# A change to a kernel

A Trainium2 kernel in raw Bass. Each change is traced through the code before it is run; then its result is given, and at the end why.

## The inputs

From the reference program:

~~~python
D_MODEL = 1024
BATCH = 1
SEQ = 256
DEPTH = 1
N_MIXERS = 4
CHUNK = 64
CONV_K = 5
PLE_DIM = 256
GDN_QK_HEADS = 8
GDN_V_HEADS = 16
GDN_HEAD_DIM = 128
GDN_KEY_WIDTH = GDN_QK_HEADS * GDN_HEAD_DIM
GDN_VAL_WIDTH = GDN_V_HEADS * GDN_HEAD_DIM
GDN_CONV_CH = 2 * GDN_KEY_WIDTH + GDN_VAL_WIDTH
GDN_IN = GDN_CONV_CH + GDN_VAL_WIDTH + 4 * GDN_V_HEADS
M2_D_INNER = 2 * D_MODEL
M2_HEAD_DIM = 64
M2_HEADS = M2_D_INNER // M2_HEAD_DIM
M2_GROUPS = 4
M2_HEADS_PER_GROUP = M2_HEADS // M2_GROUPS
M2_STATE = 128
M2_CONV_CH = M2_D_INNER + 2 * M2_GROUPS * M2_STATE
M2_IN = M2_D_INNER + M2_CONV_CH + 2 * M2_HEADS
HG_EXPAND = 128
HG_HEADS = D_MODEL // HG_EXPAND
HG_WIDTH = HG_HEADS * HG_EXPAND
HG_IN = 5 * HG_WIDTH
GLA_HEADS = 4
GLA_KEY_WIDTH = D_MODEL // 2
GLA_VAL_WIDTH = D_MODEL
GLA_K = GLA_KEY_WIDTH // GLA_HEADS
GLA_V = GLA_VAL_WIDTH // GLA_HEADS
GLA_GATE_RANK = 16
GLA_GATE_TEMP = 16.0
GLA_IN = 2 * GLA_KEY_WIDTH + 2 * GLA_VAL_WIDTH + 2 * GLA_GATE_RANK
def setup_inputs(seed=0):
    out = dict(first_inputs(seed))
    for name, value in second_inputs(seed + 1).items():
        if name != "x":
            out[name + "_2"] = value
    return out
def setup_inputs(seed=0):
    import zlib
    import numpy as np
    out = dict(_drawn_inputs(seed))
    spreads = {}
    factors = {'gdn_norm_w': 2.805,
     'moe_b_group': 8.0,
     'moe_b_router': 4.663,
     'e_norm_2': 2.729,
     'e_g_head_2': 4.725,
     'e_s_pool_2': 5.519,
     'o_norm_2': 3.845,
     'o_g_kv_2': 8.0,
     'o_g_q_2': 8.0,
     'o_g_k_2': 8.0}
    for name, (base, spread) in spreads.items():
        noise = np.random.default_rng([zlib.crc32(name.encode()), seed]).standard_normal(out[name].shape)
        drawn = base * np.exp(spread * noise) if base else spread * noise
        out[name] = jnp.asarray(drawn.astype(out[name].dtype))
    for name, factor in factors.items():
        out[name] = (out[name] * factor).astype(out[name].dtype)
    return out
~~~

## The kernel

This version passes the check below. Parts that the changes do not touch are left out, as marked.

~~~python
import numpy as np
import concourse.bass as bass
from concourse import mybir
F32 = mybir.dt.float32
ALU = mybir.AluOpType
ACT = mybir.ActivationFunctionType
AX, AXY = mybir.AxisListType.X, mybir.AxisListType.XY
P = 128
T = 256
NT = T // P
D = 1024
KT = D // P
UC = 256
QKH, VH, HD = 8, 16, 128
REP = VH // QKH
TAPS = 5
# ... lines 17 to 20 left out
CH, CD = 16, 64
IH, IDIM = 4, 64
CAP = 32
GRP = 4
# ... lines 25 to 28 left out
RING = (15, 14, 13, 12, 11, 10, 4, 5, 9, 8, 7, 6, 16, 17, 0, 1, 2, 3, 18, 19)
# ... lines 30 to 34 left out
NSLOT = 20
# ... lines 36 to 54 left out
        self.sem, self.base, self.step, self.n = sem, base, step, 0
    def up(self):
        self.n += self.step
        return self.sem, self.step
# ... lines 59 to 67 left out
    def of(self, engine, name, step=1):
# ... lines 69 to 79 left out
def constants():
# ... lines 81 to 83 left out
    half = P // 2
# ... lines 85 to 96 left out
        back = t[None, :] - t[:, None]
# ... lines 98 to 129 left out
class Build:
    def __init__(self, nc, ins, out):
# ... lines 132 to 136 left out
        self.ps = nc.alloc_psum_tensor("ps", [P, 8, 512], F32)
        self.slots = nc.alloc_sbuf_tensor("slots", [P, 6, KT, UC], F32)
# ... lines 139 to 141 left out
        self.bias_rows = nc.dram_tensor("bias_rows", (CH, 2 * T), F32, kind="Internal").ap()
        self.x = nc.alloc_sbuf_tensor("x", [P, NT, D], F32)
        self.xt = nc.alloc_sbuf_tensor("xt", [P, KT, T], F32)
# ... lines 145 to 166 left out
    def bank(self, b, n=512, at=0):
        return self.ps[:, b, at:at + n]
    def four(self, b):
        return self.bank(b).rearrange("p (n j) -> p n j", n=4)
    def two(self, b, n=512):
        return self.bank(b, n).rearrange("p (n t) -> p n t", n=2)
# ... lines 173 to 191 left out
        M, groups, done = self.nc.tensor, 4 // halves, []
# ... lines 193 to 208 left out
        M = self.nc.tensor
# ... lines 210 to 218 left out
    def turn_scalar(self, dst, ktiles, banks, turned, kept, scale=None):
        A, n = self.nc.scalar, len(banks)
# ... lines 221 to 230 left out
        al, g, new = self.alloc, Place(), self.signals.of
# ... lines 232 to 234 left out
        g.egc, g.neg = (al(n, [P, 2, 2, VH]) for n in ("egc", "neg"))
# ... lines 236 to 263 left out
        g.cn, g.vv = al("cn", [P, 4, T]), al("vv", [P, 2, T])
# ... lines 265 to 272 left out
        g.step = ((0, 0), (1, 0), (1, 1), (0, 1))
# ... lines 274 to 301 left out
        g.cleared2, g.masked, g.blank = (new("POOL", n) for n in ("w_cleared", "level_masked", "blank_made"))
# ... lines 303 to 369 left out
    def gdn_tensor(self, g):
        M, c, bank, ps = self.nc.tensor, self.c, self.bank, self.ps
        ident, hx, hq = c["ident"], g.halves, g.quarters
# ... lines 373 to 519 left out
        def turn_out(h):
            M.wait_ge(*g.o_scaled(h + 1))
            if h + 3 < QKH:
                M.wait_ge(*g.sums_kept(h + 4))
            else:
                M.wait_ge(*(g.v_kept(h + 2) if h + 2 <= QKH else self.y_made(2 * (QKH - 1))))
            for cc in range(2):
                for v in range(REP):
                    q = M.transpose(bank(2, P, (cc * 2 + v) * P), g.os[:, cc, v, :], ident)
            q.then_inc(*g.o_turned.up())
# ... lines 530 to 534 left out
        for half in range(2):
# ... lines 536 to 565 left out
        for part in range(2):
# ... lines 567 to 578 left out
        for part in range(2):
            project_half(1, 1, part)
        for part in range(2):
# ... lines 582 to 697 left out
        M, s, t = self.nc.tensor, OUT_SLOTS[0][cg], part // 2
# ... lines 699 to 710 left out
        M, s = self.nc.tensor, OUT_SLOTS[1][cg]
# ... lines 712 to 720 left out
    def gdn_scalar(self, g):
        A, bank, two, col, ps, hx = self.nc.scalar, self.bank, self.two, self.col, self.ps, g.halves
# ... lines 723 to 729 left out
        def unfold(row, b):
            src = bank(b, T).rearrange("p (c x i) -> p c x i", c=2, x=2)
# ... lines 732 to 763 left out
        def cross(h):
# ... lines 765 to 767 left out
            for x in range(2):
                for a in range(2):
                    p, w = g.quarters[2 * x + a], a ^ x
                    src = bank(4, 256).rearrange("p (c z i) -> p c z i", c=2, z=4)[p, :, 2 * w:2 * w + 2]
                    q = A.activation(g.W[h % 3][p, :, 2 * w:2 * w + 2, 32 * (1 - a):32 * (2 - a)], src, ACT.Copy,
                                     scale=-1.0)
# ... lines 774 to 778 left out
        def scale_keys(h, n):
# ... lines 780 to 784 left out
            for v in range(REP):
                q = A.activation(g.kk[h % 2][:, n, v, :], g.ktm[:, cc, :], ACT.Copy,
                                 scale=g.rates[:, h, cc, 2 + w, v:v + 1])
            q.then_inc(*g.kk_made.up())
        def decay_state(h, n):
            cc, w = g.step[n]
            A.wait_ge(*g.s_kept(3 * h + n))
            for x in range(2):
                for v in range(REP):
                    q = A.activation(g.Sd[:, w ^ x, v, :], g.S[:, w ^ x, v, :], ACT.Copy,
                                     scale=g.eg[:, x, cc, w ^ x, 2 * h + v:2 * h + v + 1])
            q.then_inc(*g.s_decayed.up())
        def silu(h):
            A.wait_ge(*g.qk_conv(2 * h + 2))
            if h > 2:
                A.wait_ge(*g.reads(3 * (h - 3) + 3))
            for cc in range(2):
                q = A.activation(g.cv[h % 3][:, :, cc * P:(cc + 1) * P].rearrange("p z (x i) -> p z x i", x=2),
                                 self.chunks(g.cn[:, 0:2], cc), ACT.Silu)
            q.then_inc(*g.qk_silu.up())
# ... lines 805 to 841 left out
        def keep_v(h):
            A.wait_ge(*g.v_turned(h + 1))
            A.wait_ge(*g.norms(h + 1))
            for cc in range(2):
                q = A.activation(g.vtm[h % 2][:, cc].rearrange("p v e -> p (v e)"), bank(2, 256, cc * 256), ACT.Copy,
                                 scale=g.invk[:, h, cc:cc + 1])
# ... lines 848 to 873 left out
        def keep_out(h):
            A.wait_ge(*g.o_turned(h + 1))
            src = bank(2).rearrange("p (c v x i) -> p c v x i", c=2, v=REP, x=2)
            y = self.yt[:, 2 * h:2 * h + 2, :]
            for cc in range(2):
                A.activation(self.chunks(y, cc), src[:, cc], ACT.Copy, scale=g.nw[:, 0:1]).then_inc(
                    *self.y_made.up())
# ... lines 881 to 967 left out
    def gdn_vector(self, g):
        V, bank, ps, hx, c = self.nc.vector, self.bank, self.ps, g.halves, self.c
# ... lines 970 to 983 left out
        def conv(h, pair, tap):
# ... lines 985 to 989 left out
            for s in (2 * pair, 2 * pair + 1):
                src, w = g.raw[:, s, tap:tap + T], g.cw[:, h, s * TAPS + tap:s * TAPS + tap + 1]
# ... lines 992 to 1077 left out
        def out(h, n):
            cc, w = g.step[n]
            V.wait_ge(*g.avs(4 * h + n + 1))
            o, src = g.o[h % 2][:, cc].rearrange("p v e -> p (v e)"), bank(7, 256, 256)
# ... lines 1082 to 1215 left out
        al, g, new = self.alloc, Place(), self.signals.of
# ... lines 1217 to 1221 left out
        g.lg = al("lg", [P, NT, NG])
# ... lines 1223 to 1231 left out
        g.pt, g.lnf = al("pt", [P, 2, T]), al("lnf", [P, 2, 2, KT])
# ... lines 1233 to 1243 left out
        g.half = lambda b: self.bank(b).rearrange("p (k s) -> p k s", k=KT // 2)
# ... lines 1245 to 1335 left out
    def moe_tensor(self, g):
        M, bank, c = self.nc.tensor, self.bank, self.c
        FT, NG = HID // P, GROUPS + EXPERTS
        def turn_raw(u):
            t, k0, n, b, added = g.raw_units[u]
# ... lines 1341 to 1346 left out
        def route(u):
            t, k0, n, b, added = g.raw_units[u]
# ... lines 1349 to 1392 left out
        M, bank = self.nc.tensor, self.bank
# ... lines 1394 to 1405 left out
    def hidden_tensor(self, g, i):
        M, bank, c, FT = self.nc.tensor, self.bank, self.c, HID // P
        for half in range(2):
            slots = self.step_slots(i, half)
# ... lines 1410 to 1438 left out
    def step_slots(self, i, j):
        slots = [RING[(12 * i + 4 * j + e) % NSLOT] for e in range(GRP)]
# ... lines 1441 to 1443 left out
    def down(self, g, i):
        M, FT = self.nc.tensor, HID // P
        slots = self.step_slots(i, 2)
# ... lines 1447 to 1463 left out
        M = self.nc.tensor
# ... lines 1465 to 1473 left out
    def moe_scalar(self, g):
        A = self.nc.scalar
        A.preload_act_table_set("natural_log_exp_and_others")
        def keep_raw(u):
            t, k0, n, b, added = g.raw_units[u]
# ... lines 1479 to 1481 left out
        def scale_rows(t):
            A.wait_ge(*g.nm_made(t + 1))
            A.wait_ge(*g.raw_turned(2 + 3 * t))
            A.activation(self.x[:, t], self.x[:, t], ACT.Identity, scale=g.stats[:, t, 25:26],
                         bias=g.nm[:, t:t + 1]).then_inc(*g.scaled.up())
# ... lines 1487 to 1499 left out
        for k in range(4):
            q = A.activation(g.xg[:, k], self.bank(0, P, k * P), ACT.Identity, scale=g.lnf[:, 0, 0, k:k + 1],
                             bias=g.lnf[:, 0, 1, k:k + 1])
        q.then_inc(*g.xg_a.up())
    def hidden_scalar(self, g, i):
        A = self.nc.scalar
# ... lines 1506 to 1519 left out
        A = self.nc.scalar
# ... lines 1521 to 1525 left out
        M = self.nc.tensor
# ... lines 1527 to 1532 left out
    def norm_scalar(self, g, row, t):
        A, var = self.nc.scalar, g.stats[:, t, 25:26]
        n = 2 * row + t + 1
        A.wait_ge(*g.var(n))
        A.activation(var, var, ACT.Ln, bias=self.col(1)).then_inc(*g.var_ln.up())
        A.wait_ge(*g.var_ln(n))
        A.activation(var, var, ACT.Exp, scale=-0.5).then_inc(*g.var_exp.up())
    def norm_kept_scalar(self, g, row, t, bank):
        A = self.nc.scalar
        A.wait_ge(*g.route_in(3))
        A.wait_ge(*g.turned(2 * t + 1))
        for k in range(4):
            q = A.activation(self.xt[:, k, t * P:(t + 1) * P], self.bank(bank, P, k * P), ACT.Identity,
                             scale=g.lnf[:, row, 0, k:k + 1], bias=g.lnf[:, row, 1, k:k + 1])
        q.then_inc(*g.xt_kept.up())
    def norm_kept_vector(self, g, row, t, bank):
        V = self.nc.vector
# ... lines 1550 to 1556 left out
        V, st = self.nc.vector, g.stats
# ... lines 1558 to 1563 left out
        V, st, x = self.nc.vector, g.stats, self.x[:, t]
# ... lines 1565 to 1567 left out
        V, x, w, b = self.nc.vector, self.x[:, t], g.rows[:, 0], g.rows[:, 1]
# ... lines 1569 to 1579 left out
    def moe_vector(self, g):
        V, c, bank, m = self.nc.vector, self.c, self.bank, g.m
        NG = GROUPS + EXPERTS
        def v(q):
            q.then_inc(*g.step.up())
            V.wait_ge(*g.step.last())
# ... lines 1586 to 1630 left out
        lg, g1, e1, e2, o1, o2 = g.lg, g.g1, g.e1, g.e2, g.o1, g.o2
# ... lines 1632 to 1686 left out
    def hidden_vector(self, g, i):
        V, bank = self.nc.vector, self.bank
# ... lines 1689 to 1698 left out
        V.wait_ge(*g.silu(i + 1))
# ... lines 1700 to 1702 left out
        if i + 1 < STEPS:
            V.wait_ge(*g.gathered(i + 2))
            V.tensor_copy(g.xg[:, 4:8], g.half(1)).then_inc(*g.xg_v.up())
    def high_out(self, g, i):
        V = self.nc.vector
# ... lines 1708 to 1722 left out
        M, FT, bank = self.nc.tensor, HID // P, self.bank
# ... lines 1724 to 1755 left out
    def spill_scalar(self, g):
        A, FT = self.nc.scalar, HID // P
        for j in range(KT // 2):
            A.wait_ge(*g.spill_x_turned(j + 1))
            A.activation(self.xt[:, 2 * j:2 * j + 2, :], self.two(j), ACT.Copy).then_inc(*g.spill_x_kept.up())
# ... lines 1761 to 1771 left out
        V = self.nc.vector
# ... lines 1773 to 1806 left out
    def moe_end_vector(self, g):
        V = self.nc.vector
        V.wait_ge(g.spill_over.sem, 1)
        def add(t):
            V.wait_ge(*(g.scattered(STEPS) if t else g.first_half(1)))
            x = self.x[:, t].rearrange("p (a n) -> p a n", a=2)
            V.scalar_tensor_tensor(x, x, ALPHA, self.ps[:, 4 + 2 * t:6 + 2 * t], ALU.mult, ALU.add).then_inc(
# ... lines 1814 to 1826 left out
        al, g, new = self.alloc, Place(), self.signals.of
# ... lines 1828 to 1844 left out
        M, n2 = self.nc.tensor, self.norm2
# ... lines 1846 to 1875 left out
        M = self.nc.tensor
# ... lines 1877 to 1882 left out
    def embed_scalar(self, g):
        A = self.nc.scalar
        def gate(cg):
            A.wait_ge(*g.projected[cg])
            A.activation(g.sg[:, cg], self.bank(4 + cg).rearrange("p (t n) -> p t n", t=NT), ACT.Sigmoid).then_inc(
                *g.gates.up())
# ... lines 1889 to 1912 left out
        V = self.nc.vector
# ... lines 1914 to 1924 left out
        al, g, new = self.alloc, Place(), self.signals.of
# ... lines 1926 to 1937 left out
        g.diag, g.rrow, g.gf = al("diag", [P, NT, P]), al("rrow", [P, T]), al("gf", [P, T])
# ... lines 1939 to 1967 left out
    def even_sync(self, g):
# ... lines 1969 to 1972 left out
        SP.dma_start(self.slots[:, 4].rearrange("p a b -> p (a b)")[:, 0:n], I["c_pool"]).then_inc(
# ... lines 1974 to 1977 left out
        SP.dma_start(g.bif[:, :], I["e_b_if_2"].to_broadcast([P, 2 * AH])).then_inc(*g.loaded.up())
# ... lines 1979 to 1990 left out
    def even_tensor(self, g):
        M, c, bank = self.nc.tensor, self.c, self.bank
        g.qk_done = [self.first_unit]
        for i in range(2):
            for s in range(4):
                if (i, s) == (0, 0):
                    M.wait_ge(*g.diag_made(1))
# ... lines 1998 to 2000 left out
                    q.then_inc(*g.r_spread.up())
                    continue
                if i > 0:
                    M.wait_ge(*g.raw_made(s + 1))
# ... lines 2005 to 2024 left out
        M.wait_ge(*g.raw_made(8))
# ... lines 2026 to 2037 left out
        M.wait_ge(*g.silu(2))
# ... lines 2039 to 2069 left out
        def pool(i):
            b = i % 2
            if i >= 2:
                M.wait_ge(*g.p_kept(i - 1))
# ... lines 2074 to 2078 left out
        def mix(i):
            b = i % 2
            M.wait_ge(*g.p_kept(i + 1))
# ... lines 2082 to 2142 left out
        M = self.nc.tensor
# ... lines 2144 to 2150 left out
        M, done = self.nc.tensor, []
# ... lines 2152 to 2162 left out
    def even_scalar(self, g):
        A, bank = self.nc.scalar, self.bank
        r = self.rms[:, 8:8 + NT]
        A.wait_ge(*g.sums_made(1))
        A.activation(r, r, ACT.Ln, scale=1.0 / D, bias=self.col(0)).then_inc(*g.st_ln.up())
        A.wait_ge(*g.st_ln(1))
        A.activation(r, r, ACT.Exp, scale=-0.5).then_inc(*g.st_exp.up())
        A.wait_ge(*g.r_spread(1))
        A.activation(g.rrow[:, :], bank(5, T), ACT.Copy).then_inc(*g.rrow_kept.up())
        A.wait_ge(*g.gates_f(1))
        A.activation(g.gf[0:2 * AH, :], self.ps[0:2 * AH, 4, 0:T], ACT.Copy).then_inc(*g.gf_kept.up())
        A.wait_ge(*g.abs_made(1))
        A.activation(g.l2[:, :, :], g.l2[:, :, :], ACT.Exp, scale=-1.0).then_inc(*g.abs_exp.up())
        A.wait_ge(*g.abs_exp(1))
        A.activation(g.l2[:, :, :], g.l2[:, :, :], ACT.Ln, bias=1.0).then_inc(*g.soft_ln.up())
        for i in range(2):
            A.wait_ge(*g.convolved(8 * i + 8))
            o = g.qk[:, 8 * i:8 * i + 8, :]
            A.activation(o, o, ACT.Silu).then_inc(*g.silu.up())
        for cg in range(4):
            A.wait_ge(*g.projected[cg])
            for t in range(NT):
                q = A.activation(g.pj[:, 0, t, cg * UC:(cg + 1) * UC], bank(cg, UC, t * UC), ACT.Copy,
                                 scale=r[:, t:t + 1])
# ... lines 2187 to 2197 left out
        for n in range(4, 20):
# ... lines 2199 to 2202 left out
            for t in range(NT):
                q = A.activation(dst[:, t], bank(i % 4, UC, t * UC), ACT.Silu if i < 8 else ACT.Copy,
                                 scale=r[:, t:t + 1])
# ... lines 2206 to 2229 left out
        A.activation(g.mm[:, 5], g.mm[:, 5], ACT.Ln, scale=1.0 / AD, bias=self.col(0)).then_inc(*g.h_ln.up())
        A.wait_ge(*g.h_ln(1))
        A.activation(g.mm[:, 5], g.mm[:, 5], ACT.Exp, scale=-0.5).then_inc(*g.h_exp.up())
# ... lines 2233 to 2242 left out
    def even_vector(self, g):
        V, c, bank = self.nc.vector, self.c, self.bank
        def v(q):
            q.then_inc(*g.step.up())
            V.wait_ge(*g.step.last())
# ... lines 2248 to 2254 left out
            q = V.tensor_scalar(g.diag[:, t], c["ident"], r[:, t:t + 1], None, ALU.mult)
        q.then_inc(*g.diag_made.up())
        V.wait_ge(*g.raw_clear(1))
        V.wait_ge(*g.loaded(5))
        V.wait_ge(*g.rrow_kept(1))
        fg = g.gt[:, :, AH:2 * AH]
        for i in range(2):
# ... lines 2262 to 2264 left out
            for s in range(4):
# ... lines 2266 to 2268 left out
                V.tensor_tensor(g.raw[:, 2 * s:2 * s + 2, 3:3 + T], bank(s).rearrange("p (n t) -> p n t", n=2),
                                g.rrow[:, :].unsqueeze(1).to_broadcast([P, 2, T]), ALU.mult).then_inc(*g.raw_made.up())
                V.wait_ge(*g.raw_made(4 * i + s + 1))
                for tap in range(4):
                    for n in range(2):
                        j = 2 * s + n
                        o, src = g.qk[:, 8 * i + j, :], g.raw[:, j, tap:tap + T]
                        if tap == 0:
                            V.tensor_scalar(o, src, g.cws[:, j, 0:1], None, ALU.mult).then_inc(*g.tap.up())
                        else:
                            V.wait_ge(*g.tap(24 * i + 6 * s + 2 * (tap - 1) + n + 1))
                            V.scalar_tensor_tensor(o, src, g.cws[:, j, tap:tap + 1], o, ALU.mult, ALU.add).then_inc(
# ... lines 2281 to 2294 left out
        V.tensor_copy(g.ab[:, :, :, :], g.ai[:, :, :].unsqueeze(3).to_broadcast([P, NT, AH, P])).then_inc(
# ... lines 2296 to 2298 left out
        for t in range(NT):
# ... lines 2300 to 2308 left out
            for h in range(AH):
                src = bank(4 + h // 2, T, (h % 2) * T) if t == 1 else bank(6, P, h * P)
# ... lines 2311 to 2315 left out
            V.reciprocal(mm[:, 4, t], mm[:, 4, t]).then_inc(*g.w_made.up())
# ... lines 2317 to 2325 left out
        for i in range(4):
            V.wait_ge(*(g.mix_done if i == 3 else g.mixed(i + 1)))
            cols = g.pj[:, 2, :, i * UC:(i + 1) * UC]
            V.tensor_tensor(cols, cols, bank(2 + i % 2).rearrange("p (t n) -> p t n", t=NT), ALU.mult).then_inc(
# ... lines 2330 to 2337 left out
        for i in range(4):
            V.wait_ge(*g.out_done[i])
            cols = self.x[:, :, i * UC:(i + 1) * UC]
            V.tensor_tensor(cols, cols, bank(i).rearrange("p (t n) -> p t n", t=NT), ALU.add).then_inc(
                *self.even_added.up())
    def odd(self):
        al, g, new = self.alloc, Place(), self.signals.of
        self.top = 0
        g.late_at = al("late", [P, const_map("late")[1]])
# ... lines 2347 to 2355 stand in the diff
        g.s4, g.rl, g.work, g.best = al("s4", [P, 4]), al("rl", [P, IH, T]), al("work", [P, T]), al("best", [P, 8])
        g.mask, g.sh, g.qn = al("mask", [P, NT, T]), al("sh", [P, NT, CH]), al("qn", [P, NT, CH])
        g.lgs = [al(f"lg{n}", [P, 4, T]) for n in range(2)]
        g.pt = al("weights", [P, 4, NT, P])
        g.mx, g.dn = al("mx", [P, NT, CH]), al("dn", [P, NT, CH])
        g.fcol = lambda at: (lambda k: g.feat[:, at + k:at + k + 1])
        g.late = self.c["late"].rearrange("p (t s) -> p t s", t=NT)
        g.pairs = ((5, 7), (4, 6))
# ... lines 2364 to 2387 stand in the diff
        self.odd_tensor(g)
        self.odd_scalar(g)
        self.odd_vector(g)
        self.odd_gpsimd(g)
        for i in range(4):
            cols = slice(i * UC, (i + 1) * UC)
            self.nc.sync.wait_ge(*g.added(i + 1))
            self.nc.sync.dma_start(self.out.rearrange("a (n p) d -> p (a n) d", p=P)[:, :, cols],
                                   self.x[:, :, cols]).then_inc(*self.stored.up())
        self.nc.sync.wait_ge(*self.stored(4))
    def odd_sync(self, g):
# ... lines 2399 to 2402 left out
        for t in range(NT):
            src = bass.AP(self.bias_rows.tensor, P, [[1, P], [2 * T, CH], [1, (t + 1) * P]])
            SP.dma_start(g.tb[t][:, :, :], src).then_inc(*g.bias_in.up())
# ... lines 2406 to 2410 left out
    def odd_tensor(self, g):
        M, c, bank = self.nc.tensor, self.c, self.bank
# ... lines 2413 to 2425 left out
        M.matmul(self.ps[0:CH, 7, :], g.rb[:, :], c["onehot"][0:BUCKETS, :], start=True, stop=True).then_inc(
# ... lines 2427 to 2435 left out
        M.wait_ge(*g.diag_made(1))
        for t in range(NT):
            q = M.matmul(bank(0, P, t * P), c["ones"], g.diag[:, t], start=True, stop=True, skip_group_check=True)
        q.then_inc(*g.r_spread.up())
# ... lines 2440 to 2445 left out
        M.wait_ge(*g.kit_made(1))
        M.wait_ge(*g.c_kept(1))
        M.wait_ge(*g.bias_kept(1))
        for t in range(NT):
            S = (t + 1) * P
# ... lines 2451 to 2455 left out
        g.q_done, g.z_done, g.out_done = [], [], []
        def queries(i):
            M.wait_ge(*self.arrived[i](self.multiplied[i].n + 1))
            if i > 1:
                M.wait_ge(*g.q_kept(i - 1))
            for n in range(2):
                for k in range(KT):
                    q = M.matmul(bank(2 + i % 2, T, n * T), self.slots[:, i, k, n * P:(n + 1) * P], self.xt[:, k, :],
# ... lines 2464 to 2466 left out
        def query_sums(i):
            M.wait_ge(*g.q_kept(i + 1))
            for n in range(2):
                for t in range(NT):
                    q = M.matmul(bank(6, 2, t * CH + 4 * i + 2 * n), g.q_squares[:, 2 * i + n, t * P:(t + 1) * P],
                                 c["columns"][:, 6:8], start=True, stop=True, skip_group_check=True)
            q.then_inc(*g.q_sums.up())
        def expand(s, t):
            w = self.slots[:, s].rearrange("p a b -> p (a b)").rearrange("p (f n) -> p f n", f=2)
            b0 = 2 * (s - 4) + 4 * t
            for b in range(2):
                for f in range(2):
                    m = M.matmul(bank(b0 + b), g.ckt[:, f, t * P:(t + 1) * P],
                                 w[:, f, b * 512:(b + 1) * 512], start=(f == 0), stop=(f == 1),
# ... lines 2481 to 2493 stand in the diff
        def logits(n):
            t, i = n // 4, n % 4
            S = (t + 1) * P
            if n == 0:
                M.wait_ge(*g.q_kept(4))
                M.wait_ge(*g.k_kept(4))
            else:
                M.wait_ge(*g.biased(n))
            for j in range(4):
                h = 4 * i + j
                r = slice(CD * (h % 2), CD * (h % 2) + CD)
                q = M.matmul(bank(h % 2, S, (j // 2) * S), g.qT[r, h // 2, t * P:(t + 1) * P],
                             g.kT[r, h // 2, 0:S], start=True, stop=True, skip_group_check=True)
# ... lines 2507 to 2513 stand in the diff
                M.wait_ge(*g.expand_kept(4))
            for j in range(4):
                for s in range(t + 1):
                    q = M.transpose(bank(2 + j // 2, P, ((j % 2) * 2 + s) * P), lg[:, j, s * P:(s + 1) * P],
                                    c["ident"])
            q.then_inc(*g.p_turned.up())
        def values(n):
            t, i = n // 4, n % 4
            M.wait_ge(*g.p_kept(n + 1))
            if n == 4:
# ... lines 2524 to 2548 stand in the diff
                g.out_done.append(self.multiplied[i].last())
        g.out_banks = (5, 3, 4, 0)
        queries(0)
        M.wait_ge(*g.relu(2))
        M.wait_ge(*g.c_norm(1))
        self.turn_tensor(g.ck, 2, [4], g.c_turned, g.c_cols)
        queries(1)
        query_sums(0)
        M.wait_ge(*g.c_cols(1))
# ... lines 2558 to 2564 left out
        M.wait_ge(*g.expand_kept(2))
        M.wait_ge(*g.scaled(1))
        self.turn_tensor(g.kk, KT, [4, 5], g.k_turned, g.k_kept)
# ... lines 2568 to 2571 left out
        M.wait_ge(*g.q_ln(1))
        expand(5, 1)
        logits(1)
        gates(0)
        gates(1)
        for n in range(4 * NT - 1):
            if n > 0:
                logits(n + 1)
# ... lines 2580 to 2600 stand in the diff
            for t in range(NT):
                for k0 in (0, 4):
                    out_product(i, t, k0)
    def odd_scalar(self, g):
        A, bank = self.nc.scalar, self.bank
        r = self.rms[:, 8:8 + NT]
        A.wait_ge(*g.sums_made(1))
        A.activation(r, r, ACT.Ln, scale=1.0 / D, bias=self.col(0)).then_inc(*g.st_ln.up())
        A.wait_ge(*g.st_ln(1))
        A.activation(r, r, ACT.Exp, scale=-0.5).then_inc(*g.st_exp.up())
        A.wait_ge(*g.bias(1))
        A.activation(g.fb[:, :], self.ps[0:CH, 7, :], ACT.Copy).then_inc(*g.bias_kept.up())
        A.wait_ge(*g.index(1))
        A.activation(g.qit[:, :, :], self.two(5), ACT.Copy)
        A.activation(g.kit[:, :], bank(6, T), ACT.Copy)
        A.wait_ge(*g.rr_made(1))
# ... lines 2617 to 2622 stand in the diff
            S = (t + 1) * P
            A.wait_ge(*g.scores(t + 1))
            if t > 0:
                A.wait_ge(*g.masked(2 * t - 1))
            for h in range(IH):
                q = A.activation(g.rl[:, h, 0:S], bank(g.pairs[t][h % 2], S, (h // 2) * S), ACT.Relu,
                                 scale=IDIM ** -0.5)
# ... lines 2630 to 2635 left out
        for t in range(NT):
            q = A.activation(g.s4[:, t:t + 1], g.s4[:, t:t + 1], ACT.Ln, scale=1.0 / UC, bias=g.eps[:, 0, t:t + 1])
        q.then_inc(*g.c_ln.up())
        A.wait_ge(*g.c_ln(1))
        A.activation(g.s4[:, 0:NT], g.s4[:, 0:NT], ACT.Exp, scale=-0.5).then_inc(*g.c_exp.up())
        A.wait_ge(*g.c_exp(1))
        for t in range(NT):
            q = A.activation(g.ck[:, t], g.ck[:, t], ACT.Copy, scale=g.s4[:, t:t + 1])
        q.then_inc(*g.c_norm.up())
        def keep_queries(i):
            A.wait_ge(*g.q_done[i])
            A.activation(g.qT[:, 2 * i:2 * i + 2, :], self.two(2 + i % 2), ACT.Copy, scale=g.feat[:, F_Q:F_Q + 1])
            A.activation(g.q_squares[:, 2 * i:2 * i + 2, :], self.two(2 + i % 2), ACT.Square).then_inc(*g.q_kept.up())
        def expand(s, t, dst):
            b0 = 2 * (s - 4) + 4 * t
# ... lines 2651 to 2664 stand in the diff
            for j in range(4):
                h = 4 * i + j
                lg = g.lgs[n % 2][:, j, 0:(t + 1) * P]
                q = A.activation(lg, lg, ACT.Exp, bias=g.mx[:, t, h:h + 1], accum_out=g.dn[:, t, h:h + 1])
            q.then_inc(*g.exps.up())
        def keep_weights(n):
            t = n // 4
            A.wait_ge(*g.p_turned(n + 1))
            if n > 0:
                A.wait_ge(*g.products(n))
            for b in range(2):
# ... lines 2676 to 2686 stand in the diff
        expand(4, 0, g.kk)
        expand(4, 1, g.kk)
        keep_queries(2)
        A.wait_ge(*g.squares(1))
        A.activation(g.sh[:, :, :], g.sh[:, :, :], ACT.Ln, scale=1.0 / CD, bias=self.col(0)).then_inc(*g.s_ln.up())
        A.wait_ge(*g.s_ln(1))
        A.activation(g.sh[:, :, :], g.sh[:, :, :], ACT.Exp, scale=-0.5).then_inc(*g.s_exp.up())
        keep_queries(3)
        self.turn_scalar(g.kT, KT, [4, 5], g.k_turned, g.k_kept, lambda k: g.feat[:, F_K:F_K + 1])
        A.wait_ge(*g.q_sums(4))
        qn = g.qn[:, :, :].rearrange("p t h -> p (t h)")
        for t in range(NT):
            q = A.activation(g.qn[:, t], bank(6, CH, t * CH), ACT.Ln, bias=g.eps[:, 1, t:t + 1])
        q.then_inc(*g.q_ln.up())
        A.wait_ge(*g.q_ln(1))
        A.activation(qn, qn, ACT.Exp, scale=-0.5).then_inc(*g.q_exp.up())
        expand(5, 0, g.vv)
        expand(5, 1, g.vv)
# ... lines 2705 to 2718 stand in the diff
            q.then_inc(*g.step.up())
            V.wait_ge(*g.step.last())
        r = self.rms[:, 8:8 + NT]
        V.wait_ge(*self.x_squared(2 * 4))
        V.tensor_reduce(g.eps[:, 1], self.rms[:, 0:8].rearrange("p (t c) -> p t c", t=NT), AX, ALU.add)
        V.tensor_reduce(r, self.rms[:, 0:8].rearrange("p (t c) -> p t c", t=NT), AX, ALU.add).then_inc(
            *g.sums_made.up())
        V.wait_ge(*g.sums_made(1))
        V.tensor_scalar(g.eps[:, 0], g.eps[:, 1], 1e-6 / D, 1e-12, ALU.mult, ALU.add)
        v(V.tensor_scalar(g.eps[:, 1], g.eps[:, 1], 64e-6 / D, 64e-12, ALU.mult, ALU.add))
        V.wait_ge(*g.st_exp(1))
# ... lines 2730 to 2736 stand in the diff
        V.tensor_tensor(g.kit[:, :], g.kit[:, :], bank(0, T), ALU.mult).then_inc(*g.kit_made.up())
        for t in range(NT):
            S = (t + 1) * P
            V.wait_ge(*g.relu(t + 1))
            wk, mk = g.work[:, 0:S], g.mask[:, t, 0:S]
# ... lines 2742 to 2746 left out
            q.then_inc(*g.masked.up())
            V.wait_ge(*g.masked(2 * t + 1))
# ... lines 2749 to 2753 left out
            V.tensor_tensor(mk, wk, g.late[:, t, 0:S], ALU.subtract).then_inc(*g.masked.up())
        byh = lambda x: x.rearrange("p (h d) -> p h d", h=CH)
        squares = g.pq[:, 0].rearrange("p t (h d) -> p t h d", h=CH)
        V.wait_ge(*g.expand_kept(2))
        keys = g.kk[:, :, :].rearrange("p t (h d) -> p t h d", h=CH)
        v(V.tensor_tensor(squares, keys, keys, ALU.mult))
        V.tensor_reduce(g.sh[:, :, :], squares, AX, ALU.add).then_inc(*g.squares.up())
        V.wait_ge(*g.s_exp(1))
        for t in range(NT):
            q = V.tensor_tensor(keys[:, t], keys[:, t], g.sh[:, t].unsqueeze(2).to_broadcast([P, CH, CD]), ALU.mult)
        q.then_inc(*g.scaled.up())
        def maxima(n):
            t, i = n // 4, n % 4
            S, lg = (t + 1) * P, g.lgs[n % 2]
            V.wait_ge(*g.bias_masked(n + 1))
            V.wait_ge(*g.logits(n + 1))
            if n == 0:
                V.wait_ge(*g.q_exp(1))
            if n > 1:
                V.wait_ge(*g.p_turned(n - 1))
            for j in range(4):
                h = 4 * i + j
                q = V.scalar_tensor_tensor(lg[:, j, 0:S], bank(h % 2, S, (j // 2) * S), g.qn[:, t, h:h + 1],
                                           g.tb[t][:, h, ::-1], ALU.mult, ALU.add)
            q.then_inc(*g.biased.up())
            V.wait_ge(*g.biased(n + 1))
# ... lines 2780 to 2836 stand in the diff
            V.tensor_tensor(cols, cols, self.two(g.out_banks[i]), ALU.add).then_inc(*g.added.up())
    def odd_gpsimd(self, g):
        G = self.nc.gpsimd
        G.wait_ge(*g.bias_in(2))
        for t in range(NT):
            S = (t + 1) * P
            G.wait_ge(*g.masked(2 * t + 2))
            for i in range(4):
                o = g.tb[t][:, 4 * i:4 * i + 4, :]
                G.tensor_tensor(o, o, g.mask[:, t, 0:S][:, ::-1].unsqueeze(1).to_broadcast([P, 4, S]),
                                ALU.add).then_inc(*g.bias_masked.up())
def pack_units(w, rows_of_tiles=None):
    K, N = w.shape
    return w.reshape(K // D, KT, P, N // UC, UC).transpose(0, 3, 2, 1, 4)
def layout(I):
    A = {}
# ... lines 2853 to 2856 left out
    heads = []
    for h in range(QKH):
        parts = [np.concatenate([sec["q"][:, h * HD:(h + 1) * HD], sec["k"][:, h * HD:(h + 1) * HD]], 1),
                 sec["v"][:, h * UC:(h + 1) * UC], sec["z"][:, h * UC:(h + 1) * UC]]
        heads.append(np.stack([pack_units(q)[0, 0] for q in parts]))
    cols = lambda w: pack_units(w)[0]
# ... lines 2863 to 2907 left out
    A = layout(I)
    for k in KEEP:
        A[k] = I[k]
# ... lines 2911 to 2920 left out
    A = arrays_of(inputs)
# ... lines 2922 to 2926 left out
~~~

## The check

Each version is built for the chip and then run in the instruction-level simulator with its race detector on. The run must end, and the outputs must be finite and agree with the reference within bounds. A version can fail by a data race, a semaphore race, a deadlock, NaN or inf, wrong values, a read of memory that it has not written, or a refusal by the build. The simulator fills memory that was never written with NaN and refuses most reads of bytes that still belong to an earlier tile.

## Change 1, to the kernel above

~~~diff
--- before.py
+++ after.py
@@ -2347,9 +2347,10 @@
         self.const_views("late", g.late_at)
         self.top, g.feat = self.even_top, self.even_feat
         g.wki, g.rb = al("wki", [P, KT, 132]), al("rb", [BUCKETS, CH])
-        g.eps, g.neg, g.rr, g.diag = al("eps", [P, 2, NT]), al("neg", [P, NT]), al("rr", [P, NT]), al("diag", [P, NT, P])
+        g.eps, g.rr, g.diag = al("eps", [P, 2, NT]), al("rr", [P, NT]), al("diag", [P, NT, P])
         g.pq, g.fb = al("pq", [P, 2, NT, D]), al("fb", [CH, 2 * T])
         g.xn, g.kk, g.vv = (al(n, [P, NT, D]) for n in ("xn", "kk", "vv"))
+        g.rrow = al("rrow", [P, T])
         g.tb = [al(f"tb{t}", [P, CH, (t + 1) * P]) for t in range(NT)]
         g.ck, g.ckt = al("ck", [P, NT, UC]), al("ckt", [P, 2, T])
         g.qit, g.kit, g.wi = al("qit", [P, 2, T]), al("kit", [P, T]), al("wi", [P, NT, IH])
@@ -2364,24 +2365,27 @@
         g.z_banks = (6, 7, 7, 4)
         g.qT, g.kT = self.yt[:, 0:8], self.yt[:, 8:16]
         g.q_squares = g.xn[:, :, :].rearrange("p t d -> p (t d)").rearrange("p (k t) -> p k t", k=KT)
+        g.ot = g.q_squares
+        g.zt, g.ze = (g.pq[:, a].rearrange("p t d -> p (t d)").rearrange("p (k t) -> p k t", k=KT) for a in (1, 0))
         g.bias_out, g.bias_in = (new("SP", n, 16) for n in ("bias_rows_stored", "bias_tiles_in"))
         (g.r_spread, g.bias, g.index, g.scores, g.c_turned, g.expanded, g.q_sums, g.k_turned, g.logits, g.p_turned,
-         g.products, g.out_turned) = (
+         g.products, g.shares_spread) = (
             new("PE", n) for n in ("odd_norms_spread", "bias_rows", "index_product", "index_scores", "c_turned",
                                    "expanded", "q_sums", "k_turned", "logits_product", "weights_turned",
-                                   "values_product", "out_turned"))
+                                   "values_product", "shares_spread"))
         (g.st_ln, g.st_exp, g.bias_kept, g.index_kept, g.c_kept, g.relu, g.c_sq, g.c_ln, g.c_exp,
-         g.c_norm, g.q_kept, g.c_cols, g.z_kept, g.expand_kept, g.s_ln, g.s_exp, g.k_kept, g.exps, g.p_kept,
-         g.out_kept, g.q_ln, g.q_exp) = (
+         g.c_norm, g.q_kept, g.c_cols, g.z_step, g.z_sigmoid, g.expand_kept, g.s_ln, g.s_exp, g.k_kept, g.exps, g.p_kept,
+         g.q_ln, g.q_exp, g.rrow_kept) = (
             new("ACT", n) for n in ("st_ln", "st_exp", "bias_kept", "index_kept", "c_kept", "relu_kept",
                                     "c_squares", "c_ln", "c_exp", "c_normed", "q_kept", "c_cols_kept",
-                                    "z_kept", "expanded_kept", "squares_ln", "squares_exp",
-                                    "k_cols_kept", "weights_exp", "weights_kept", "out_cols_kept",
-                                    "q_squares_ln", "q_squares_exp"))
-        (g.sums_made, g.diag_made, g.rr_made, g.kit_made, g.step, g.masked, g.squares, g.scaled, g.biased, g.maxed, g.raw_made, g.z_made, g.gate_made,
+                                    "z_step", "z_sigmoid", "expanded_kept", "squares_ln", "squares_exp",
+                                    "k_cols_kept", "weights_exp", "weights_kept",
+                                    "q_squares_ln", "q_squares_exp", "norms_kept"))
+        (g.sums_made, g.diag_made, g.rr_made, g.kit_made, g.step, g.masked, g.squares, g.scaled, g.biased, g.maxed, g.shared, g.share_made, g.first_kept, g.z_kept, g.z_made, g.gate_made,
          g.out_made, g.added) = (
             new("DVE", n) for n in ("odd_square_sums", "odd_diagonal_made", "factors_made", "index_keys_scaled", "vector_step", "mask_made", "squares_made", "k_scaled",
-                                    "logits_biased", "maxima_made", "out_rows_kept", "z_silu", "out_gate",
+                                    "logits_biased", "maxima_made", "weights_normed", "shares_made", "first_out_kept", "z_kept",
+                                    "z_silu", "out_gate",
                                     "out_made", "odd_added"))
         g.bias_masked, = (new("POOL", n) for n in ("bias_masked",))
         self.odd_sync(g)
@@ -2481,13 +2485,13 @@
                                  skip_group_check=True)
             m.then_inc(*g.expanded.up())
         def gates(part):
-            u, t, k0 = part // 4, part % 4 // 2, 4 * (part % 2)
+            u, n, k0 = part // 4, part % 4 // 2, 4 * (part % 2)
             if part % 4 == 0:
                 M.wait_ge(*self.arrived[u](self.multiplied[u].n + 1))
-                M.wait_ge(*(g.expand_kept(4), g.expand_kept(4), g.z_kept(2), g.raw_made(1))[u])
+                M.wait_ge(*(g.expand_kept(4), g.expand_kept(4), g.z_kept(2), g.out_made(1))[u])
             for k in range(k0, k0 + 4):
-                q = M.matmul(bank(g.z_banks[u], UC, t * UC), self.xt[:, k, t * P:(t + 1) * P], self.slots[:, u, k, :],
-                             start=(t == 0 and k == 0), stop=(k == KT - 1), skip_group_check=True)
+                q = M.matmul(bank(g.z_banks[u], T, n * T), self.slots[:, u, k, n * P:(n + 1) * P], self.xt[:, k, :],
+                             start=(n == 0 and k == 0), stop=(k == KT - 1), skip_group_check=True)
             if part % 4 == 3:
                 q.then_inc(*self.multiplied[u].up())
                 g.z_done.append(self.multiplied[u].last())
@@ -2507,7 +2511,7 @@
             q.then_inc(*g.logits.up())
         def turn_weights(n):
             t, lg = n // 4, g.lgs[n % 2]
-            M.wait_ge(*g.exps(n + 1))
+            M.wait_ge(*(g.shared(n + 1) if t == 0 else g.exps(n + 1)))
             if n > 0:
                 M.wait_ge(*g.p_kept(n))
             else:
@@ -2524,25 +2528,27 @@
                 M.wait_ge(*g.z_kept(1))
             if n == 6:
                 M.wait_ge(*g.z_kept(3))
-            for j in range(4):
-                h = 4 * i + j
+            for k in (2 * i, 2 * i + 1):
                 for s in range(t + 1):
-                    q = M.matmul(bank(4 + 2 * t + h // 8, CD, (h % 8) * CD), g.pt[:, j, s, :],
-                                 g.vv[:, s, h * CD:(h + 1) * CD], start=(s == 0), stop=(s == t),
-                                 skip_group_check=True)
+                    for h in (2 * k, 2 * k + 1):
+                        r = slice(CD * (h % 2), CD * (h % 2) + CD)
+                        q = M.matmul(self.ps[r, 4 + 2 * t + k // 4, (k % 4) * P:(k % 4 + 1) * P],
+                                     g.vv[:, s, h * CD:(h + 1) * CD], g.pt[:, h % 4, s, :], start=(s == 0),
+                                     stop=(s == t), skip_group_check=True)
             q.then_inc(*g.products.up())
-        def turn_out(n, b):
-            t, half = n // 2, n % 2
-            M.wait_ge(*g.out_made(n + 1))
+        def spread_shares(half, b):
+            M.wait_ge(*g.share_made(half + 1))
             for k in range(4):
-                q = M.transpose(bank(b, P, k * P), g.xn[:, t, (4 * half + k) * P:(4 * half + k + 1) * P], c["ident"])
-            q.then_inc(*g.out_turned.up())
+                h = 8 * half + 2 * k
+                q = M.matmul(bank(b, P, k * P), g.dn[:, 1, h:h + 2].unsqueeze(2).to_broadcast([P, 2, CD]), c["ident"],
+                             start=True, stop=True, skip_group_check=True)
+            q.then_inc(*g.shares_spread.up())
         def out_product(i, t, k0):
             if t == 0 and k0 == 0:
                 M.wait_ge(*self.arrived[i](self.multiplied[i].n + 1))
-            M.wait_ge(*g.out_kept(2 * t + k0 // 4 + 1))
+            M.wait_ge(*g.out_made(2 * t + k0 // 4 + 1))
             for k in range(k0, k0 + 4):
-                q = M.matmul(bank(g.out_banks[i], UC, t * UC), self.xt[:, k, t * P:(t + 1) * P], self.slots[:, i, k, :],
+                q = M.matmul(bank(g.out_banks[i], UC, t * UC), g.ot[:, k, t * P:(t + 1) * P], self.slots[:, i, k, :],
                              start=(t == 0 and k == 0), stop=(k == KT - 1), skip_group_check=True)
             if t == 1 and k0 > 0:
                 q.then_inc(*self.multiplied[i].up())
@@ -2580,21 +2586,21 @@
             gates(2 * n + 2)
             turn_weights(n)
             gates(2 * n + 3)
+            if n == 4 * NT - 2:
+                M.wait_ge(*g.first_kept(1))
+                spread_shares(0, 5)
             values(n)
-        M.wait_ge(*g.raw_made(1))
-        turn_out(0, 5)
+        M.wait_ge(*g.gate_made(1))
+        out_product(0, 0, 0)
         turn_weights(4 * NT - 1)
-        out_product(0, 0, 0)
+        spread_shares(1, 1)
+        out_product(0, 0, 4)
         values(4 * NT - 1)
-        turn_out(1, 0)
-        turn_out(2, 1)
-        out_product(0, 0, 4)
         out_product(1, 0, 0)
         out_product(1, 0, 4)
-        turn_out(3, 2)
         out_product(0, 1, 0)
+        out_product(1, 1, 0)
         out_product(0, 1, 4)
-        out_product(1, 1, 0)
         out_product(1, 1, 4)
         M.wait_ge(*g.z_kept(4))
         for i in range(2, 4):
@@ -2617,6 +2623,8 @@
         for t in range(NT):
             q = A.activation(g.wi[:, t], bank(6, IH, T + t * IH), ACT.Copy, scale=g.rr[:, t:t + 1])
         q.then_inc(*g.index_kept.up())
+        A.wait_ge(*g.r_spread(1))
+        A.activation(g.rrow[:, :], bank(0, T), ACT.Copy).then_inc(*g.rrow_kept.up())
         A.wait_ge(*g.c_done)
         A.activation(g.ck[:, :, :], self.two(4), ACT.Copy).then_inc(*g.c_kept.up())
         for t in range(NT):
@@ -2651,14 +2659,14 @@
             A.wait_ge(*g.expanded(2 * (s - 4) + t + 1))
             A.activation(dst[:, t].rearrange("p (b n) -> p b n", b=2), self.ps[:, b0:b0 + 2], ACT.Copy).then_inc(
                 *g.expand_kept.up())
-        def keep_gates(u):
-            A.wait_ge(*g.z_done[u])
-            cols = slice(u * UC, (u + 1) * UC)
-            for t in range(NT):
-                src = bank(g.z_banks[u], UC, t * UC)
-                A.activation(g.pq[:, 1, t, cols], src, ACT.Copy, scale=r[:, t:t + 1])
-                q = A.activation(g.pq[:, 0, t, cols], src, ACT.Exp, scale=g.neg[:, t:t + 1])
-            q.then_inc(*g.z_kept.up())
+        def sigmoid(u):
+            e = g.ze[:, 2 * u:2 * u + 2, :]
+            A.wait_ge(*g.z_kept(u + 1))
+            A.activation(e, g.zt[:, 2 * u:2 * u + 2, :], ACT.Exp, scale=-1.0).then_inc(*g.z_step.up())
+            A.wait_ge(*g.z_step(2 * u + 1))
+            A.activation(e, e, ACT.Ln, bias=1.0).then_inc(*g.z_step.up())
+            A.wait_ge(*g.z_step(2 * u + 2))
+            A.activation(e, e, ACT.Exp, scale=-1.0).then_inc(*g.z_sigmoid.up())
         def weights(n):
             t, i = n // 4, n % 4
             A.wait_ge(*g.maxed(n + 1))
@@ -2676,11 +2684,6 @@
                 q = A.activation(g.pt[:, 2 * b:2 * b + 2, 0:t + 1], bank(2 + b).rearrange(
                     "p (h s j) -> p h s j", h=2, s=2)[:, :, 0:t + 1], ACT.Copy)
             q.then_inc(*g.p_kept.up())
-        def keep_out(n, b):
-            t, half = n // 2, n % 2
-            A.wait_ge(*g.out_turned(n + 1))
-            A.activation(self.xt[:, 4 * half:4 * half + 4, t * P:(t + 1) * P], self.four(b), ACT.Copy).then_inc(
-                *g.out_kept.up())
         keep_queries(0)
         self.turn_scalar(g.ckt, 2, [4], g.c_turned, g.c_cols, g.fcol(F_KV))
         keep_queries(1)
@@ -2705,14 +2708,10 @@
         for n in range(4 * NT):
             if n > 0:
                 keep_weights(n - 1)
+            weights(n)
             if n % 2 == 1:
-                keep_gates(n // 2)
-            weights(n)
-        keep_out(0, 5)
+                sigmoid(n // 2)
         keep_weights(4 * NT - 1)
-        keep_out(1, 0)
-        keep_out(2, 1)
-        keep_out(3, 2)
     def odd_vector(self, g):
         V, c, bank = self.nc.vector, self.c, self.bank
         def v(q):
@@ -2730,7 +2729,6 @@
         for t in range(NT):
             q = V.tensor_scalar(g.diag[:, t], c["ident"], r[:, t:t + 1], None, ALU.mult)
         q.then_inc(*g.diag_made.up())
-        V.tensor_scalar(g.neg[:, :], r, -1.0, None, ALU.mult)
         V.scalar_tensor_tensor(g.rr[:, :], r, IH ** -0.5, r, ALU.mult, ALU.mult).then_inc(*g.rr_made.up())
         V.wait_ge(*g.index_kept(1))
         V.wait_ge(*g.r_spread(1))
@@ -2780,57 +2778,69 @@
             m = g.mx[:, t, 4 * i:4 * i + 4]
             v(V.tensor_reduce(m, lg[:, :, 0:S], AX, ALU.max))
             V.tensor_scalar(m, m, -1.0, None, ALU.mult).then_inc(*g.maxed.up())
+        def share_first(n):
+            lg, d = g.lgs[n % 2][:, :, 0:P], g.dn[:, 0, 4 * n:4 * n + 4]
+            V.wait_ge(*g.exps(n + 1))
+            v(V.reciprocal(d, d))
+            V.tensor_tensor(lg, lg, d.unsqueeze(2).to_broadcast([P, 4, P]), ALU.mult).then_inc(*g.shared.up())
+        def keep_gates(u):
+            V.wait_ge(*g.z_done[u])
+            V.wait_ge(*g.rrow_kept(1))
+            V.tensor_tensor(g.zt[:, 2 * u:2 * u + 2, :], self.two(g.z_banks[u]),
+                            g.rrow[:, :].unsqueeze(1).to_broadcast([P, 2, T]), ALU.mult).then_inc(*g.z_kept.up())
         def silu(u):
-            z, e = (g.pq[:, a, :, u * UC:(u + 1) * UC] for a in (1, 0))
-            V.wait_ge(*g.z_kept(u + 1))
-            v(V.tensor_scalar(e, e, 1.0, None, ALU.add))
-            v(V.reciprocal(e, e))
-            V.tensor_tensor(z, z, e, ALU.mult).then_inc(*g.z_made.up())
-        def half_of(t, half):
-            return slice(half * 512, half * 512 + 512), slice(half * 8, half * 8 + 8)
-        def first_rows():
-            V.wait_ge(*g.products(4))
-            V.wait_ge(*g.exps(4))
-            v(V.reciprocal(g.dn[:, 0], g.dn[:, 0]))
-            V.tensor_tensor(byh(g.xn[:, 0]), self.ps[:, 4:6].rearrange("p b (h d) -> p (b h) d", h=8),
-                            g.dn[:, 0].unsqueeze(2).to_broadcast([P, CH, CD]), ALU.mult).then_inc(*g.raw_made.up())
-        def gate_first(half):
-            cols, heads = half_of(0, half)
+            z = g.zt[:, 2 * u:2 * u + 2, :]
+            V.wait_ge(*g.z_sigmoid(u + 1))
+            V.tensor_tensor(z, z, g.ze[:, 2 * u:2 * u + 2, :], ALU.mult).then_inc(*g.z_made.up())
+        part = lambda a, t, half: a[:, 4 * half:4 * half + 4, t * P:(t + 1) * P]
+        def out_rows(t, half, src):
             V.wait_ge(*g.z_made(2 * half + 2))
-            V.wait_ge(*g.raw_made(1))
-            V.tensor_tensor(g.xn[:, 0, cols], g.xn[:, 0, cols], g.pq[:, 1, 0, cols], ALU.mult).then_inc(*g.out_made.up())
-        def gate_second(half):
-            cols, heads = half_of(1, half)
+            if t > 0:
+                V.wait_ge(*g.gate_made(half + 1))
+            V.tensor_tensor(part(g.ot, t, half), src, part(g.zt, t, half), ALU.mult).then_inc(*g.out_made.up())
+        def share(half):
+            d = g.dn[:, 1, 8 * half:8 * half + 8]
+            V.wait_ge(*g.exps(2 * half + 6))
+            V.reciprocal(d, d).then_inc(*g.share_made.up())
+        def gate(half, b):
+            z = part(g.zt, 1, half)
             V.wait_ge(*g.z_made(2 * half + 2))
-            V.wait_ge(*g.exps(2 * half + 6))
-            v(V.reciprocal(g.dn[:, 1, heads], g.dn[:, 1, heads]))
-            z = g.pq[:, 1, 1, cols].rearrange("p (h d) -> p h d", h=8)
-            V.tensor_tensor(z, z, g.dn[:, 1, heads].unsqueeze(2).to_broadcast([P, 8, CD]), ALU.mult).then_inc(
-                *g.gate_made.up())
-        def second_rows(half):
-            cols, heads = half_of(1, half)
-            V.wait_ge(*g.products(2 * half + 6))
-            V.wait_ge(*g.gate_made(half + 1))
-            V.tensor_tensor(g.xn[:, 1, cols], bank(6 + half), g.pq[:, 1, 1, cols], ALU.mult).then_inc(*g.out_made.up())
+            V.wait_ge(*g.shares_spread(half + 1))
+            V.tensor_tensor(z, z, self.four(b), ALU.mult).then_inc(*g.gate_made.up())
         maxima(0)
         maxima(1)
+        share_first(0)
+        keep_gates(0)
         maxima(2)
+        share_first(1)
         silu(0)
         maxima(3)
+        share_first(2)
+        keep_gates(1)
         maxima(4)
-        first_rows()
+        share_first(3)
         silu(1)
-        gate_first(0)
+        V.wait_ge(*g.products(2))
+        out_rows(0, 0, self.four(4))
         maxima(5)
+        V.wait_ge(*g.products(4))
+        V.tensor_copy(part(g.ot, 0, 1), self.four(5)).then_inc(*g.first_kept.up())
+        keep_gates(2)
         maxima(6)
+        silu(2)
         maxima(7)
-        silu(2)
-        gate_second(0)
+        share(0)
+        keep_gates(3)
+        gate(0, 5)
+        share(1)
         silu(3)
-        gate_first(1)
-        second_rows(0)
-        gate_second(1)
-        second_rows(1)
+        V.wait_ge(*g.first_kept(1))
+        out_rows(0, 1, part(g.ot, 0, 1))
+        V.wait_ge(*g.products(6))
+        out_rows(1, 0, self.four(6))
+        gate(1, 1)
+        V.wait_ge(*g.products(8))
+        out_rows(1, 1, self.four(7))
         for i in range(4):
             V.wait_ge(*g.out_done[i])
             cols = self.x[:, :, i * UC:(i + 1) * UC]
~~~

### Trace

1. The diff, in order.
- Allocation: `neg` goes, `rrow` [P,T] comes. `ot` aliases `xn`; `zt`/`ze` alias `pq[:,1]`/`pq[:,0]`.
- Semaphores: `raw_made`, `out_kept` and `out_turned` go. `shares_spread`, `z_step`, `z_sigmoid`, `rrow_kept`, `shared`, `share_made` and `first_kept` come. `z_kept` moves to DVE.
- `gates`: output now feature-major in banks 6,7,7,4; u=3 waits `out_made(1)`.
- `turn_weights`: t=0 waits `shared`.
- `values`: output feature-major, two partition halves, banks 4 to 7.
- `spread_shares` into banks 5 and 1; `out_product` reads `ot`.
- PE tail reordered.
- ACT: `rrow` copied from bank 0; `sigmoid` replaces `keep_gates`; `keep_out` removed.
- DVE: new `share_first`, `keep_gates`, `silu`, `out_rows`, `share`, `gate` and a new order.

2. `gates`. u=0: n=0,k=0 starts bank 6 and clears its bits. n=1,k=0 has no start and overwrites columns 256..511 where bits are clear, then k=1..7 add. Result tile 2u+n matches `zt[:, 2*u:2*u+2, :]`. u=3 writes bank 4 at part 12, behind `out_made(1)`, the DVE read of bank 4. The groups are correct.

3. `values`: do two interleaved groups clear each other? For n=4, k=0: s=0,h=0 starts partitions 0:64; s=0,h=1 starts 64:128; then s=1 adds to each. The Trainium skill (PSUM page) puts the cleared region at bank × written quadrants, so the halves do not touch. k=1 starts only after k=0 is complete. `h % 4` runs 0,1,2,3, matching `pt`. n=7 gives k=6,7 in bank 7. Closed by the `r` slices.

4. `spread_shares`: stationary column m holds `dn[:,1,h+m//64]`, moving is identity, so out[m,n] is the reciprocal for token n and head h+m//64. That is the layout `gate` needs. Both operands are SBUF and the output is PSUM; a zero step in a free dimension is an ordinary access pattern. `share(0)` waits `exps(6)` and `share(1)` waits `exps(8)`, the last producers of each eight heads.

5. Queue progress, first trips. DVE: `maxima(0)`, `maxima(1)`, `share_first(0)` (exps 1), `keep_gates(0)` (z_done after `gates(3)`). PE at n=0 needs shared 1 for `turn_weights(0)` and p_kept 1 for `values(0)`; ACT gives it in `keep_weights(0)`. `maxima(2)` needs logits 3, issued after `values(0)`. ACT `sigmoid(0)` needs z_kept 1, already issued on DVE. z_step targets 1 and 2 match.

6. Middle trip. PE n=3: `logits(4)`, `gates(8)` waits z_kept 2, given by `keep_gates(1)` after `share_first(2)`. `turn_weights(3)` needs shared 4, behind `maxima(4)`, whose logits 5 is issued first. `silu(1)` needs z_sigmoid 2, issued after `weights(3)`. `out_rows(0,0)` then gives out_made 1, which `gates(12)` at n=5 needs. No cycle.

7. Last trips. PE n=6: `gates(15)`, first_kept 1, share_made 1, spread into bank 5, `values(6)` with z_kept 3. DVE: `share(0)`, `keep_gates(3)`, `gate(0,5)`, `share(1)`, `silu(3)`, `out_rows(0,1)`, `out_rows(1,0)`, `gate(1,1)`. `share(1)` needs exps 8, which needs only maxed 8 and products 6. `out_product(0,0,4)` needs out_made 2, before `gate(1,1)` on DVE. `values(7)` needs p_kept 8. Everything drains.

8. Bank reuse at the tail. Bank 5 for `out_product(0,...)` waits `gate_made(1)`. Bank 1 for the second spread follows share_made 2, and `maxima(7)` has waited biased 8 before it. Bank 3 follows p_kept 8, bank 4 z_kept 4, and bank 0 biased 8 by way of DVE. Closed.

9. SBUF aliases. `ot` overwrites `q_squares`: PE reads those before q_sums 4, ACT turns that into q_exp 1, and `maxima(0)` waits it. `ze` over `squares`: the DVE reduce finished before s_exp 1. `first_kept` and `out_rows(0,1)` are separated by a wait. `gate` changes `zt` columns 128.. of tiles after z_made covers them.

10. Numbers. exp(-z), ln(1+e), exp(-ln) is the sigmoid. `rrow` is the ones-times-diagonal product, so every partition holds r by token. Values agree.

11. The new ACT read: `A.wait_ge(*g.r_spread(1))`, then `A.activation(g.rrow[:, :], bank(0, T), ACT.Copy)`. Later overwrite of bank 0 by `expand(4, 0)`: PE has waited `c_kept(1)`, an ACT instruction behind this one on a FIFO queue. That side closes.

12. Does another engine use bank 0 at that moment? DVE runs `V.wait_ge(*g.index_kept(1))`, `V.wait_ge(*g.r_spread(1))`, then `V.tensor_tensor(g.kit[:, :], g.kit[:, :], bank(0, T), ALU.mult)`. ACT raises index_kept 1 and its very next engine instruction is the bank 0 read, behind the same `r_spread(1)`. Both engines become ready on the same events, and each streams 256 columns over 128 partitions of bank 0.

13. Is there an ordering line? DVE waits `rrow_kept(1)` only in `keep_gates`, long after. ACT has no wait on `kit_made`. The kernel above prints the DVE lines between `rr_made` and the multiply consecutively, so no hidden wait lies there. The Trainium skill's PSUM page says ScalarE and VectorE reading one bank × quadrant together is a collision, reads against reads included, with wrong data for the readers. In `even_vector` the `rrow_kept(1)` wait stands before the `raw` multiplies; here it is absent.

14. Weighing. The dataflow, counts, layouts and reuse all close. What remains is the unordered ACT and DVE read of bank 0, ready together on every schedule. It is a reported bank conflict if the detector counts two reads, and goes unreported if only pairs with a write are counted. The likelier forecast is a report of the PSUM conflict, with real doubt on that point.

Verdict before the run: it fails with a data race (chance of passing: 45 in 100).

### Result

The version was refused by the build.

~~~text
AssertionError: matmul: the stationary operand (lhsT) lowers to [[27500, 128], [1, 2], [0, 64]], which must be a [K, M] pattern with exactly one free dimension (got 3 dims including the partition dim); slice or rearrange lhsT so its free dims merge (the compiler back end: "RHS AP can only have one free dimension")
  line 153, in __init__: stage()
  line 2392, in odd: self.odd_tensor(g)
  line 2591, in odd_tensor: spread_shares(0, 5)
  line 2543, in spread_shares: q = M.matmul(bank(b, P, k * P), g.dn[:, 1, h:h + 2].unsqueeze(2).to_broadcast([P, 2, CD]), c["ident"],
~~~

## Trying a fix

The message belongs to the stationary operand of the first matmul in `spread_shares(0, 5)`. `g.dn[:, 1, h:h + 2].unsqueeze(2).to_broadcast([P, 2, CD])` lowers to `[27500, 128]` for the partitions, `[1, 2]` for two heads and `[0, 64]` for the repeats. A step of 1 and a step of 0 cannot merge into one step over 128 columns, so two free dimensions remain where one is allowed. Step 4 of the trace took the zero step as ordinary and missed this limit. The change's new `q = M.matmul(...)` line set it off. A repair must keep token order along the output and each head's reciprocal over 64 partitions. One matmul per head does so: the stationary pattern becomes only `[0, 64]`, and the output slice picks the partition half, as in `values`. Swapping the operands would give the wrong layout. The stationary operands printed in `gates`, `values` and `out_product` each have one free dimension.

~~~diff
--- before.py
+++ after.py
@@ -2540,7 +2540,9 @@
             M.wait_ge(*g.share_made(half + 1))
             for k in range(4):
-                h = 8 * half + 2 * k
-                q = M.matmul(bank(b, P, k * P), g.dn[:, 1, h:h + 2].unsqueeze(2).to_broadcast([P, 2, CD]), c["ident"],
-                             start=True, stop=True, skip_group_check=True)
+                for a in range(2):
+                    h = 8 * half + 2 * k + a
+                    q = M.matmul(self.ps[a * CD:(a + 1) * CD, b, k * P:(k + 1) * P],
+                                 g.dn[:, 1, h:h + 1].to_broadcast([P, CD]), c["ident"],
+                                 start=True, stop=True, skip_group_check=True)
             q.then_inc(*g.shares_spread.up())
         def out_product(i, t, k0):
~~~

Each stationary operand now has 128 rows and one free dimension of 64 columns, and two outputs fill partitions 0:64 and 64:128 of each tile. Their starts clear different quadrants, and earlier column tiles keep their data. `shares_spread` still rises once, after the last matmul. A refusal of the zero step itself is a small risk. The larger one is the unordered ACT and DVE read of bank 0 from steps 12 and 13, which this patch leaves and the detector may report. Chance of passing: 62 in 100.

The patched version failed with a data race.

~~~text
PsumBankConflict: PSUM bank conflict (core 0): DVE READ(ps) and the earlier Activation READ(ps) both use PSUM bank 0, partitions 0-31, and nothing orders them: the earlier instruction is Activation instruction #774 and engine DVE is only synchronized with Activation instructions through #773. Two engines may not access one 2048-byte PSUM bank within the same 32-partition quadrant at the same time, reads included and whether or not their bytes overlap (here partitions 0-127 on Activation and 0-127 on DVE): the bank is one single-ported RAM per partition and the hardware does not arbitrate. On trn2 the NEFF runs to completion and NRT reports TRAINIUM_NC_ERROR_TYPE_PSUM_COLLISION (NRT_EXEC_COMPLETED_WITH_ERR, code 1004), a colliding read can return corrupted data and a colliding Activation or DVE write is mostly dropped; measured for every pairing of a PE write, an Activation read or write and a DVE read or write in one block, clean across quadrants and across banks. Order the two with a semaphore wait, or put them on different banks. (neuron-cc's scheduler fences such pairs, in a pass 
~~~

### A second try, on top of the first

The operand fault is gone: the patched version built and ran. The message shows the fault that the refusal hid, found in steps 12 and 13 of the trace. Activation instruction #774 reads bank 0 and DVE is synchronized with Activation only through #773. #774 is likely `A.activation(g.rrow[:, :], bank(0, T), ACT.Copy)`, which directly follows the increment of `index_kept`. The DVE read is likely `V.tensor_tensor(g.kit[:, :], g.kit[:, :], bank(0, T), ALU.mult)`. It waits `index_kept(1)` and `r_spread(1)`, so nothing orders it after the copy; both cover partitions 0-127. The change's added copy set this off. The message text is cut at its end. A repair can order the two reads: `rrow_kept(1)`, raised by the copy, is the missing wait. Making ACT wait `kit_made(1)` would also order them, but would hold the ACT queue.

~~~diff
--- before.py
+++ after.py
@@ -2735,4 +2735,5 @@
         V.wait_ge(*g.index_kept(1))
         V.wait_ge(*g.r_spread(1))
+        V.wait_ge(*g.rrow_kept(1))
         V.tensor_tensor(g.kit[:, :], g.kit[:, :], bank(0, T), ALU.mult).then_inc(*g.kit_made.up())
         for t in range(NT):
~~~

DVE now reads bank 0 only after the ACT copy has completed. No cycle arises: the copy needs `r_spread(1)` and ACT work ahead of `index_kept(1)`, both of which DVE already awaited, and PE needs nothing from `kit_made` to supply them. No count or allocation changes. The later users of banks 1, 4, 5, 6 and 7 recount as ordered. The remaining risk is a fault later in the run, in the tail's races or in the values, which this early report hid. Chance of passing: 85 in 100.

The patched version passed the check.

The run confirms that both faults are gone for the check; the patched version was not run on a chip. The patch cures them. The new wait fixes one order for two bank 0 reads that may not overlap anyway, so it gives up only an overlap that the PSUM rule forbids. The operand split costs eight matmuls per `spread_shares` call in place of four. No other place to mend shows in the printed lines.

## Why change 1 failed

By the build's rule the free dimensions of lhsT have to merge into one, which needs the outer step to equal the inner step times the inner count. Before the change VectorE applied the shares as an elementwise broadcast, outside that rule. The second rule, on the Trainium skill's PSUM page, forbids two engines one bank × quadrant at once, reads included. Before the change only DVE read the norms in bank 0.

On a chip. The build refuses this version, so no program exists and nothing reaches a chip.

The trace in hindsight. Step 4 went wrong. It stated the column arithmetic correctly, then closed with "a zero step in a free dimension is an ordinary access pattern". That tested the step and not the number of free dimensions. The other stationary operands that the diff adds, such as `g.vv[:, s, h * CD:(h + 1) * CD]` and `self.slots[:, u, k, n * P:(n + 1) * P]`, each have one free dimension, so this was the new shape to question. Step 14's statement that the layouts "all close" inherits the error. Step 7's "needs only maxed 8 and products 6" is too narrow: `weights(7)` stands behind `keep_weights(6)` on ACT, which also waits `p_turned(7)`. PE issues `turn_weights(6)` without need of exps 8, so no cycle follows.

Steps 11 to 13 describe a real second fault, and steps 12 and 13 are the deciding ones that hold. The first try's run reported it once the build no longer refused, which also settles step 14's doubt: the detector counts two reads. The patched version orders them. The verdict of a data race was still wrong for this version, since the build refused it before any simulation.

To carry over. When a change gives a matmul a new view as its stationary operand, broadcast or not, write out its [step, count] pairs and confirm that the free dimensions merge into one; a repeat of several elements, step 1 over step 0, does not. When it adds a second engine's access to a PSUM bank, read or write, look for a wait or a chain of waits that orders the two accesses wherever they share a 32-partition quadrant.
